# A change to a kernel

A Trainium2 kernel in Tile for eight cores. Each change is traced through the code before it is run; then its result is given, and at the end why.

## The inputs

From the reference program:

~~~python
D_MODEL = 2048
BATCH = 1
SEQ = 512
DEPTH = 2
N_MIXERS = 2
N_SSD_LAYERS = (DEPTH + 1) // 2
N_SB_LAYERS = DEPTH // 2
PLE_DIM = 256
SSD_EXPAND = 2
SSD_D_INNER = SSD_EXPAND * D_MODEL
SSD_HEAD_DIM = 64
SSD_N_HEADS = SSD_D_INNER // SSD_HEAD_DIM
SSD_N_GROUPS = 8
SSD_HEADS_PER_GROUP = SSD_N_HEADS // SSD_N_GROUPS
SSD_D_STATE = 128
SSD_D_CONV = 4
SSD_CHUNK = 128
SSD_CONV_DIM = SSD_D_INNER + 2 * SSD_N_GROUPS * SSD_D_STATE
SSD_IN_DIM = SSD_D_INNER + SSD_CONV_DIM + SSD_N_HEADS
SB_HEAD_DIM = 128
SB_N_HEADS = D_MODEL // SB_HEAD_DIM
SB_WIDTH = SB_N_HEADS * SB_HEAD_DIM
SB_QBLOCK = 128
NORM_EPS = 1e-6
GATED_NORM_EPS = 1e-5
kernel_name = "ssd_stickbreaking_interleaved_ple"
_drawn_inputs = setup_float32
def setup_float32(seed: int = 0) -> dict:
    key = jax.random.key(0)
    ks = jax.random.split(key, 24)
    f32 = jnp.float32
    nrm = lambda k, shape, sc: jax.random.normal(k, shape, f32) * sc
    dt0 = jnp.exp(jax.random.uniform(ks[7], (N_SSD_LAYERS, SSD_N_HEADS), f32)
                  * (math.log(0.1) - math.log(0.001)) + math.log(0.001))
    return {
        "x": nrm(ks[0], (BATCH, SEQ, D_MODEL), 1.0),
        "p": nrm(ks[1], (DEPTH, BATCH, SEQ, PLE_DIM), 1.0),
        "norm_w": 1.0 + nrm(ks[2], (DEPTH, D_MODEL), 0.02),
        "ssd_in_w": nrm(ks[3], (N_SSD_LAYERS, D_MODEL, SSD_IN_DIM), D_MODEL ** -0.5),
        "ssd_conv_w": nrm(ks[4], (N_SSD_LAYERS, SSD_D_CONV, SSD_CONV_DIM), SSD_D_CONV ** -0.5),
        "ssd_conv_b": nrm(ks[5], (N_SSD_LAYERS, SSD_CONV_DIM), 0.02),
        "ssd_dt_bias": dt0 + jnp.log(-jnp.expm1(-dt0)),
        "ssd_a_log": jnp.log(jax.random.uniform(ks[8], (N_SSD_LAYERS, SSD_N_HEADS), f32, 1.0, 16.0)),
        "ssd_d": 1.0 + nrm(ks[9], (N_SSD_LAYERS, SSD_N_HEADS), 0.02),
        "ssd_gnorm_w": 1.0 + nrm(ks[10], (N_SSD_LAYERS, SSD_D_INNER), 0.02),
        "ssd_out_w": nrm(ks[11], (N_SSD_LAYERS, SSD_D_INNER, D_MODEL), SSD_D_INNER ** -0.5),
        "sb_in_w": nrm(ks[12], (N_SB_LAYERS, D_MODEL, 4 * SB_WIDTH), D_MODEL ** -0.5),
        "sb_qn_w": 1.0 + nrm(ks[13], (N_SB_LAYERS, SB_HEAD_DIM), 0.02),
        "sb_kn_w": 1.0 + nrm(ks[14], (N_SB_LAYERS, SB_HEAD_DIM), 0.02),
        "sb_out_w": nrm(ks[15], (N_SB_LAYERS, SB_WIDTH, D_MODEL), SB_WIDTH ** -0.5),
        "ple_norm_w": 1.0 + nrm(ks[16], (DEPTH, D_MODEL), 0.02),
        "ple_gate_w": nrm(ks[17], (DEPTH, D_MODEL, D_MODEL), D_MODEL ** -0.5),
        "ple_proj_w": nrm(ks[18], (DEPTH, PLE_DIM, D_MODEL), 0.5 * PLE_DIM ** -0.5),
    }
def setup_float32(seed=0):
    import zlib
    import numpy as np
    out = dict(_drawn_inputs(seed))
    spreads = {}
    factors = {'ssd_conv_b': 2.789,
     'ssd_d': 5.352,
     'ssd_gnorm_w': 4.082,
     'sb_qn_w': 8.0,
     'sb_kn_w': 8.0,
     'ple_norm_w': 8.0}
    for name, (base, spread) in spreads.items():
        noise = np.random.default_rng([zlib.crc32(name.encode()), seed]).standard_normal(out[name].shape)
        drawn = base * np.exp(spread * noise) if base else spread * noise
        out[name] = __import__('jax').numpy.asarray(drawn.astype(out[name].dtype))
    for name, factor in factors.items():
        out[name] = (out[name] * factor).astype(out[name].dtype)
    return out
def setup_inputs():
    return {k: jnp.asarray(v).astype(jnp.bfloat16) for k, v in setup_float32(0).items()}
~~~

## The kernel

This version passes the check below. Lines that stand in the diff are not repeated here, as marked.

~~~python
from concourse import bass, mybir
from concourse.masks import make_identity
BF = mybir.dt.bfloat16
F32 = mybir.dt.float32
ACT = mybir.ActivationFunctionType
ALU = mybir.AluOpType
GROUPS = [list(range(8))]
NCH = 4
L = 128
D = 2048
KT = 16
EPS = 1e-6
GEPS = 1e-5
def input_shard_spec():
    ax = ("core_a", "core_b", "hbm")
    return {
        "x": (None, None, ax),
        "norm_w": (None, ax),
        "ssd_dt_bias": (None, ax),
        "ssd_a_log": (None, ax),
        "ssd_d": (None, ax),
        "ssd_gnorm_w": (None, ax),
        "ssd_out_w": (None, None, ax),
        "sb_out_w": (None, None, ax),
        "ple_norm_w": (None, ax),
        "ple_gate_w": (None, None, ax),
        "ple_proj_w": (None, None, ax),
    }
def bc_in(ap, n):
    p, m = ap.shape
    return ap.unsqueeze(2).to_broadcast([p, m, n])
def bc_mid(ap, n):
    p, m = ap.shape
    return ap.unsqueeze(1).to_broadcast([p, n, m])
def kernel(tc, ins, outs):
    nc = tc.nc
    ins = {k: v[tuple(slice(None) for _ in v.shape)] for k, v in ins.items()}
    V, S, P, T, SP = nc.vector, nc.scalar, nc.gpsimd, nc.tensor, nc.sync
    pid_sp = nc.sync.partition_id()
    pid_ac = nc.scalar.partition_id()
    x = ins["x"][0]
    in_w = ins["ssd_in_w"][0]
    sb_w = ins["sb_in_w"][0]
    out = outs[0][0]
    P0_cm = tc.tile_pool(name="keep", bufs=1)
    P0 = P0_cm.__enter__()
    work_cm = tc.tile_pool(name="work", bufs=2)
    work = work_cm.__enter__()
    ps_mm_cm = tc.tile_pool(name="psmm", bufs=4, space=bass.MemoryType.PSUM)
    ps_mm = ps_mm_cm.__enter__()
    ps_tp_cm = tc.tile_pool(name="pstp", bufs=2, space=bass.MemoryType.PSUM)
    ps_tp = ps_tp_cm.__enter__()
    ps_sm_cm = tc.tile_pool(name="pssm", bufs=2, space=bass.MemoryType.PSUM)
    ps_sm = ps_sm_cm.__enter__()
    def mm(shape):
        return ps_mm.tile(shape, F32, name="mm", tag="mm")
    def tpp(shape):
# ... lines 58 to 77 stand in the diff
    SL_bf = P0.tile([128, 128], BF, name="SL_bf")
    mats = P0.tile([128, 3, 128], F32, name="mats")
    nhalf = P0.tile([128, 8], F32, name="nhalf")
# ... lines 81 to 146 stand in the diff
    V.memset(mats[:], 1.0)
    V.memset(one_bf[:], 1.0)
    P.affine_select(out=mats[:, 0, :], in_=mats[:, 0, :], pattern=[[1, 128]], compare_op=ALU.is_ge, fill=0.0, base=0, channel_multiplier=-1)
    P.affine_select(out=mats[:, 1, :], in_=mats[:, 1, :], pattern=[[-1, 128]], compare_op=ALU.is_gt, fill=0.0, base=0, channel_multiplier=1)
    tps = tpp([128, 4])
    T.transpose(tps[:], nstage[:], ident[0:4, 0:4])
    V.tensor_copy(cols[:, 0:4], tps[:])
    def tapcol(t, j):
        i = CW + (4 * t + j if j < 4 else 16 + 4 * (j - 4) + t)
# ... lines 156 to 162 stand in the diff
    sems = iter(cc.sems)
    def bcast(dst, src, pat):
        sem = next(sems)
        inc = cc.remote_dma_broadcast_einops(dst, src, remote_sem=sem, repeat=pat)
        cc.wait_inc(sem, inc, acquire=[dst])
    def rstd_of(dst, src, n, scale, eps):
# ... lines 169 to 183 stand in the diff
        r = work.tile([128, 1], F32, name=nm, tag=nm, bufs=4)
        rstd_of(r[:], ssum[:], 1, scale, eps)
        return r
# ... lines 187 to 194 stand in the diff
    tps = tpp([128, 40])
    T.transpose(tps[:], stage[:], ident[0:40, 0:40])
    V.tensor_copy(cols[:, 4:44], tps[:])
    V.tensor_scalar(qk_w[:], cols[:, QN:QN + 1], cols[:, QN + 1:QN + 2], 128.0 ** -0.5, op0=ALU.mult, op1=ALU.mult)
# ... lines 199 to 225 stand in the diff
            V.scalar_tensor_tensor(dv[:, 0, c * 8:(c + 1) * 8], dtp[:, c, :], rx[c][:], rows24[:, 0:8], op0=ALU.mult, op1=ALU.add)
# ... lines 227 to 501 stand in the diff
~~~

## The check

Each version is built for the chip and then run in the instruction-level simulator with its race detector on. The run must end, and the outputs must be finite and agree with the reference within bounds. A version can fail by a data race, a semaphore race, a deadlock, NaN or inf, wrong values, a read of memory that it has not written, or a refusal by the build. The simulator fills memory that was never written with NaN and refuses most reads of bytes that still belong to an earlier tile. Tile gives a tile its slot at its first write; tiles of one tag take their slots in the order in which the code first writes them, while other ready work may be reordered; a deadlock over slots is found when the kernel is built.

## Change 1, to the kernel above

~~~diff
--- before.py
+++ after.py
@@ -58,20 +58,37 @@
         return ps_tp.tile(shape, BF, name="tp", tag="tp")
     def smp(shape):
         return ps_sm.tile(shape, F32, name="sm", tag="sm")
+    def f520(nm):
+        return work.tile([128, 520], F32, name=nm, tag="f520", bufs=5)
+    def b512(nm):
+        return work.tile([128, 512], BF, name=nm, tag="b512", bufs=8)
+    def f256(nm):
+        return work.tile([128, 256], F32, name=nm, tag="f256", bufs=4)
+    def b256(nm):
+        return work.tile([128, 256], BF, name=nm, tag="b256", bufs=5)
+    def heads(ap):
+        return ap.rearrange("p (h d) -> p h d", h=8)
     ygat = [P0.tile([128, 8, 4, L], BF, name=f"ygat{c}") for c in range(NCH)]
     agp = [P0.tile([128, 2, 8, 129], F32, name=f"agp{i}") for i in range(2)]
     agat = [agp[c // 2][:, c % 2] for c in range(NCH)]
-    bgat = [P0.tile([128, 8, 129], F32, name=f"bgat{c}") for c in range(NCH)]
+    bgat = [P0.tile([128, 8, 129], F32, name=f"bgat{c}")[:] for c in range(NCH)]
     ogat = [ygat[c][:, :, 0:2, :] for c in range(NCH)]
     W_out = P0.tile([128, 32, 256], BF, name="W_out")
     W_pr = P0.tile([128, 4, 256], BF, name="W_pr")
+    W_g0 = P0.tile([128, KT, 256], BF, name="W_g0")
+    W_x = P0.tile([128, KT, 512], BF, name="W_x")
+    W_bc = P0.tile([128, 2, KT, 128], BF, name="W_bc")
+    W_z = P0.tile([128, KT, 512], BF, name="W_z")
+    W_dt = P0.tile([128, KT, 8], BF, name="W_dt")
+    W_vg = W_x
+    W_qk = [P0.tile([128, 8, 512], BF, name="W_qk0")[:], W_bc[:].rearrange("p a k c -> p (a k c)").rearrange("p (k c) -> p k c", c=512)]
+    wz = W_z[:].rearrange("p k c -> p (k c)").rearrange("p (a k c) -> p a k c", a=2, c=256)
+    W_so, W_g1 = wz[:, 0], wz[:, 1]
     h = P0.tile([128, NCH, 256], F32, name="h")
+    p_sb = h[:].bitcast(BF).rearrange("p c (l f) -> p (c l) f", l=2)
     xs = P0.tile([128, NCH, 256], BF, name="xs")
     pph = P0.tile([128, 2 * NCH, 256], BF, name="pph")
-    W_g0 = P0.tile([128, KT, 256], BF, name="W_g0")
-    W_qk = [P0.tile([128, 8, 512], BF, name="W_qk0")]
     ident = P0.tile([128, 128], BF, name="ident")
-    identf = P0.tile([128, 128], F32, name="identf")
     one_bf = P0.tile([1, 128], BF, name="one_bf")
     qk_w = P0.tile([128, 1], F32, name="qk_w")
     U_bf = P0.tile([128, 128], BF, name="U_bf")
@@ -81,66 +98,83 @@
     halfc = P0.tile([128, 1], F32, name="halfc")
     cols = P0.tile([128, 64], F32, name="cols")
     rows24 = P0.tile([128, 24], F32, name="rows24")
-    A_cm = tc.tile_pool(name="ssd", bufs=1)
-    A = A_cm.__enter__()
-    W_x = A.tile([128, KT, 512], BF, name="W_x")
-    W_z = A.tile([128, KT, 512], BF, name="W_z")
-    W_b = A.tile([128, KT, 128], BF, name="W_b")
-    W_c = A.tile([128, KT, 128], BF, name="W_c")
-    W_dt = A.tile([128, KT, 8], BF, name="W_dt")
-    rb = A.tile([128, 512], F32, name="rb")
-    xpre = A.tile([128, 6, 515], BF, name="xpre")
-    dec = [A.tile([128, 8, 128], BF, name=f"dec{c}") for c in range(NCH)]
-    stf = A.tile([128, 512], F32, name="stf")
-    stage = A.tile([40, 128], BF, name="stage")
-    nstage = A.tile([4, 128], BF, name="nstage")
-    p_sb = h[:].bitcast(BF).rearrange("p c (l f) -> p (c l) f", l=2)
-    srow = A.tile([1, 24], BF, name="srow")
+    diagD = P0.tile([128, 4, 128], BF, name="diagD")
+    rb = P0.tile([128, 512], F32, name="rb")
+    xpre = P0.tile([128, 6, 259], BF, name="xpre")
+    dec = [P0.tile([128, 8, 128], BF, name=f"dec{c}") for c in range(NCH)]
+    stf = P0.tile([128, 512], F32, name="stf")
+    stage = P0.tile([40, 128], BF, name="stage")
+    nstage = P0.tile([4, 128], BF, name="nstage")
+    srow = P0.tile([1, 24], BF, name="srow")
+    dt = P0.tile([128, NCH * 8], F32, name="dt")
+    adt = P0.tile([128, NCH * 8], F32, name="adt")
+    ex = P0.tile([128, 3, NCH * 8], F32, name="ex")
+    dv = P0.tile([128, 4, NCH * 8], F32, name="dv")
+    ea = P0.tile([128, 8], F32, name="ea")
+    kT = P0.tile([128, 2, 512], BF, name="kT")
+    vv = P0.tile([128, NCH, 256], BF, name="vv")
+    order_cm = tc.manual_schedule(engines={mybir.EngineType.PE, mybir.EngineType.SP})
+    order_cm.__enter__()
     sbv = sb_w.rearrange("(k p) (j c) -> p k j c", p=128, j=4)
     cw, cb = ins["ssd_conv_w"][0], ins["ssd_conv_b"]
     NW0, NW1, PN, GN, CW, CB, QN = 0, 2, 4, 8, 12, 36, 42
     def row(c0, n):
         return stage[c0 - 4:c0 - 4 + n, :]
+    def load_x(q):
+        return SP.dma_start(
+            out=W_x[:, :, q * 256:(q + 1) * 256],
+            in_=in_w[:, bass.ds(pid_sp * 512 + 4096 + q * 256, 256)].rearrange("(k p) c -> p k c", p=128),
+        )
     SP.dma_start(out=xs[:], in_=x.rearrange("(c p) f -> p c f", p=128))
     S.dma_start(out=nstage[:], in_=ins["norm_w"].rearrange("l (k p) -> (l k) p", p=128))
     P.dma_start(out=srow[:, 0:8], in_=ins["ssd_dt_bias"])
     P.dma_start(out=srow[:, 8:16], in_=ins["ssd_a_log"])
     P.dma_start(out=srow[:, 16:24], in_=ins["ssd_d"])
-    SP.dma_start(out=W_b[:], in_=in_w[:, bass.ds(pid_sp * 128 + 8192, 128)].rearrange("(k p) c -> p k c", p=128))
+    SP.dma_start(out=row(PN, 4), in_=ins["ple_norm_w"].rearrange("l (k p) -> (l k) p", p=128))
+    SP.dma_start(out=row(GN, 4), in_=ins["ssd_gnorm_w"][0].rearrange("(k p) -> k p", p=128))
     for t in range(4):
         S.dma_start(out=row(CW + 4 * t, 4), in_=cw[t, bass.ds(pid_ac * 512, 512)].rearrange("(k p) -> k p", p=128))
     S.dma_start(out=row(CW + 16, 4), in_=cw[:, bass.ds(pid_ac * 128 + 4096, 128)])
     S.dma_start(out=row(CW + 20, 4), in_=cw[:, bass.ds(pid_ac * 128 + 5120, 128)])
-    SP.dma_start(out=W_c[:], in_=in_w[:, bass.ds(pid_sp * 128 + 9216, 128)].rearrange("(k p) c -> p k c", p=128))
-    S.dma_start(out=row(CB, 4), in_=cb[0, bass.ds(pid_ac * 512, 512)].rearrange("(k p) -> k p", p=128))
-    S.dma_start(out=row(CB + 4, 1), in_=cb[:, bass.ds(pid_ac * 128 + 4096, 128)])
-    S.dma_start(out=row(CB + 5, 1), in_=cb[:, bass.ds(pid_ac * 128 + 5120, 128)])
-    P.dma_start(out=row(PN, 4), in_=ins["ple_norm_w"].rearrange("l (k p) -> (l k) p", p=128))
-    P.dma_start(out=row(GN, 4), in_=ins["ssd_gnorm_w"][0].rearrange("(k p) -> k p", p=128))
-    P.dma_start(out=row(QN, 1), in_=ins["sb_qn_w"])
-    P.dma_start(out=row(QN + 1, 1), in_=ins["sb_kn_w"])
-    SP.dma_start(out=W_dt[:], in_=in_w[:, bass.ds(pid_sp * 8 + 10240, 8)].rearrange("(k p) c -> p k c", p=128))
-    for q in range(2):
-        SP.dma_start(
-            out=W_x[:, :, q * 256:(q + 1) * 256],
-            in_=in_w[:, bass.ds(pid_sp * 512 + 4096 + q * 256, 256)].rearrange("(k p) c -> p k c", p=128),
-        )
-    for q in range(2):
-        SP.dma_start(
-            out=W_z[:, q * 8:(q + 1) * 8, :],
-            in_=in_w[q * 1024:(q + 1) * 1024, bass.ds(pid_sp * 512, 512)].rearrange("(k p) c -> p k c", p=128),
-        )
-    for q in range(4):
-        SP.dma_start(
-            out=W_out[:, q * 8:(q + 1) * 8, :],
-            in_=ins["ssd_out_w"][0, q * 1024:(q + 1) * 1024, :].rearrange("(k p) c -> p k c", p=128),
-        )
-    SP.dma_start(out=W_pr[:], in_=ins["ple_proj_w"].rearrange("l (k p) c -> p (l k) c", p=128))
-    SP.dma_start(out=p_sb, in_=ins["p"].rearrange("l b (c q) f -> q (l b c) f", q=128))
-    for q in range(2):
-        SP.dma_start(out=W_g0[:, q * 8:(q + 1) * 8, :], in_=ins["ple_gate_w"][0, q * 1024:(q + 1) * 1024, :].rearrange("(k p) c -> p k c", p=128))
-    for j in range(2):
-        SP.dma_start(out=W_qk[0][:, :, j * 256:(j + 1) * 256], in_=sbv[:, 0:8, j, bass.ds(pid_sp * 256, 256)])
+    SP.dma_start(out=row(QN, 1), in_=ins["sb_qn_w"])
+    SP.dma_start(out=row(QN + 1, 1), in_=ins["sb_kn_w"])
+    SP.dma_start(out=row(CB, 4), in_=cb[0, bass.ds(pid_sp * 512, 512)].rearrange("(k p) -> k p", p=128))
+    SP.dma_start(out=row(CB + 4, 1), in_=cb[:, bass.ds(pid_sp * 128 + 4096, 128)])
+    SP.dma_start(out=row(CB + 5, 1), in_=cb[:, bass.ds(pid_sp * 128 + 5120, 128)])
+    load_x(0)
+    def load_rest(after):
+        d = SP.dma_start(out=W_dt[:], in_=in_w[:, bass.ds(pid_sp * 8 + 10240, 8)].rearrange("(k p) c -> p k c", p=128))
+        tc.add_manual_dep(d.ins, after.ins.name, mybir.DependencyInfo(mybir.DependencyClass.Sync, mybir.DependencyReason.DATA), reason="the gathers go first")
+        load_x(1)
+        for i in range(2):
+            SP.dma_start(out=W_bc[:, i], in_=in_w[:, bass.ds(pid_sp * 128 + 8192 + 1024 * i, 128)].rearrange("(k p) c -> p k c", p=128))
+        for q in range(2):
+            SP.dma_start(
+                out=W_z[:, q * 8:(q + 1) * 8, :],
+                in_=in_w[q * 1024:(q + 1) * 1024, bass.ds(pid_sp * 512, 512)].rearrange("(k p) c -> p k c", p=128),
+            )
+        for q in range(4):
+            SP.dma_start(
+                out=W_out[:, q * 8:(q + 1) * 8, :],
+                in_=ins["ssd_out_w"][0, q * 1024:(q + 1) * 1024, :].rearrange("(k p) c -> p k c", p=128),
+            )
+        SP.dma_start(out=W_pr[:], in_=ins["ple_proj_w"].rearrange("l (k p) c -> p (l k) c", p=128))
+        SP.dma_start(out=p_sb, in_=ins["p"].rearrange("l b (c q) f -> q (l b c) f", q=128))
+        for q in range(2):
+            SP.dma_start(out=W_g0[:, q * 8:(q + 1) * 8, :], in_=ins["ple_gate_w"][0, q * 1024:(q + 1) * 1024, :].rearrange("(k p) c -> p k c", p=128))
+        for j in range(2):
+            SP.dma_start(out=W_qk[0][:, :, j * 256:(j + 1) * 256], in_=sbv[:, 0:8, j, bass.ds(pid_sp * 256, 256)])
+    def load_vg():
+        for j in range(2):
+            SP.dma_start(out=W_vg[:, :, j * 256:(j + 1) * 256], in_=sbv[:, :, 2 + j, bass.ds(pid_sp * 256, 256)])
+    def load_k():
+        for j in range(2):
+            SP.dma_start(out=W_qk[1][:, :, j * 256:(j + 1) * 256], in_=sbv[:, 8:16, j, bass.ds(pid_sp * 256, 256)])
+    def load_tail():
+        for q in range(2):
+            SP.dma_start(out=W_so[:, q * 8:(q + 1) * 8, :], in_=ins["sb_out_w"][0, q * 1024:(q + 1) * 1024, :].rearrange("(k p) c -> p k c", p=128))
+        for q in range(2):
+            SP.dma_start(out=W_g1[:, q * 8:(q + 1) * 8, :], in_=ins["ple_gate_w"][1, q * 1024:(q + 1) * 1024, :].rearrange("(k p) c -> p k c", p=128))
     make_identity(nc, ident[:])
     V.memset(nhalf[:], -0.5)
     V.memset(halfc[:], 0.5)
@@ -156,7 +190,7 @@
         return cols[:, i:i + 1]
     cc_cm = tc.collective(
         replica_groups=GROUPS,
-        shared_outs=[t[:] for t in (*ygat, *agp, *bgat)],
+        shared_outs=[t[:] for t in (*ygat, *agp)] + bgat,
         sems=7 * NCH,
     )
     cc = cc_cm.__enter__()
@@ -169,15 +203,19 @@
         m = work.tile([128, 8], F32, name="rst", tag="rst", bufs=4)
         V.tensor_scalar(m[:, 0:n], src, scale, eps, op0=ALU.mult, op1=ALU.add)
         P.tensor_tensor(out=dst, in0=m[:, 0:n], in1=nhalf[:, 0:n], op=ALU.pow)
-    def send(src, sq, wcol, gat):
+    def send_pay(src, sq, wcol):
         pay = work.tile([128, 129], F32, name="pay", tag="pay", bufs=4)
-        junk = work.tile([128, 256], BF, name="junk4", tag="junk4")
+        junk = b256("junk")
         pt = tpp([128, 2, 128])
         for j in range(2):
             T.transpose(pt[:, j, :], src[:, j * 128:(j + 1) * 128], ident[:])
         S.activation(junk[:], sq, ACT.Square, accum_out=pay[:, 128:129])
-        V.tensor_tensor(pay[:, 0:128].bitcast(BF).rearrange("p (j t) -> p j t", j=2), pt[:], bc_in(cols[:, wcol:wcol + 2], 128), op=ALU.mult)
+        last = V.tensor_tensor(pay[:, 0:128].bitcast(BF).rearrange("p (j t) -> p j t", j=2), pt[:], bc_in(cols[:, wcol:wcol + 2], 128), op=ALU.mult)
+        return pay, last
+    def send(src, sq, wcol, gat):
+        pay, last = send_pay(src, sq, wcol)
         bcast(gat, pay[:], "R p f -> S p R f")
+        return last
     def recv_rstd(c, gat, scale, eps, nm):
         ssum = work.tile([128, 1], F32, name="ssum", tag="ssum")
         V.tensor_reduce(ssum[:], gat[c][:, :, 128:129].rearrange("p r o -> p (r o)"), axis=mybir.AxisListType.X, op=ALU.add)
@@ -187,8 +225,8 @@
     def hview(gat, c, kk):
         return gat[c][:, kk // 2, (kk % 2) * 64:(kk % 2) * 64 + 64].bitcast(BF)
     for c in range(NCH):
-        send(xs[:, c, :], xs[:, c, :], NW0, agat[c])
-    V.tensor_copy(identf[:], ident[:])
+        last = send(xs[:, c, :], xs[:, c, :], NW0, agat[c])
+    load_rest(last)
     V.tensor_copy(U_bf[:], mats[:, 0, :])
     V.tensor_copy(SL_bf[:], mats[:, 1, :])
     V.memset(xpre[:, :, 0:3], 0.0)
@@ -199,27 +237,23 @@
     rps = smp([128, 24])
     T.matmul(rps[:], lhsT=one_bf[:], rhs=srow[:], start=True, stop=True)
     V.tensor_copy(rows24[:], rps[:])
-    WA_cm = tc.tile_pool(name="ssdwork", bufs=2)
-    WA = WA_cm.__enter__()
+    for j in range(4):
+        P.tensor_tensor(out=diagD[:, j, :].rearrange("p (a d) -> p a d", a=2), in0=ident[:].rearrange("p (a d) -> p a d", a=2), in1=bc_in(rows24[:, 16 + 2 * j:18 + 2 * j], 64), op=ALU.mult)
     rx = []
-    for c in range(NCH):
+    def norm_rows(c):
         r = recv_rstd(c, agat, 1.0 / D, EPS, "rx")
         rx.append(r)
-        dg = work.tile([128, 128], F32, name="dg", tag="dg")
-        V.tensor_scalar(dg[:], identf[:], r[:], None, op0=ALU.mult)
+        dg = work.tile([128, 129], F32, name="dg", tag="pay", bufs=4)
+        V.tensor_scalar(dg[:, 0:128], ident[:], r[:], None, op0=ALU.mult)
         ps = smp([128, 128])
-        T.matmul(ps[:], lhsT=mats[:, 2, :], rhs=dg[:], start=True, stop=True)
+        T.matmul(ps[:], lhsT=mats[:, 2, :], rhs=dg[:, 0:128], start=True, stop=True)
         S.activation(rb[:, c * L:(c + 1) * L], ps[:], ACT.Copy)
     exp_box = []
     def after_exp(ins_):
         tc.add_manual_dep(ins_.ins, exp_box[-1].ins.name, mybir.DependencyInfo(mybir.DependencyClass.NoSync, mybir.DependencyReason.DATA), reason="act table order")
         return ins_
-    dt = A.tile([128, NCH * 8], F32, name="dt")
-    adt = A.tile([128, NCH * 8], F32, name="adt")
-    ex = A.tile([128, 3, NCH * 8], F32, name="ex")
     def decays():
         dtp = smp([128, NCH, 8])
-        dv = A.tile([128, 4, NCH * 8], F32, name="dv")
         for c in range(NCH):
             for k in range(KT):
                 T.matmul(dtp[:, c, :], lhsT=hview(agat, c, k), rhs=W_dt[:, k, :], start=(k == 0), stop=(k == KT - 1))
@@ -227,275 +261,361 @@
         S.activation(dv[:, 1, :], dv[:, 0, :], ACT.Abs)
         S.activation(dv[:, 2, :], dv[:, 1, :], ACT.Exp, scale=-1.0)
         S.activation(dv[:, 3, :], dv[:, 2, :], ACT.Ln, bias=1.0)
-        ea = A.tile([128, 8], F32, name="ea")
         S.activation(ea[:], rows24[:, 8:16], ACT.Exp)
         V.scalar_tensor_tensor(dt[:], dv[:, 0, :], 0.0, dv[:, 3, :], op0=ALU.max, op1=ALU.add)
         V.scalar_tensor_tensor(adt[:].rearrange("p (c h) -> p c h", c=NCH), dt[:].rearrange("p (c h) -> p c h", c=NCH), -1.0, bc_mid(ea[:], NCH), op0=ALU.mult, op1=ALU.mult)
+    def decay_cols():
         exs = smp([128, 3, NCH * 8])
         for i in range(3):
             T.matmul(exs[:, i, :], lhsT=mats[:, i, :], rhs=adt[:], start=True, stop=True)
         S.activation(ex[:], exs[:], ACT.Exp)
-        for c in range(NCH):
-            rh = WA.tile([128, 8, 128], BF, name="rh", tag="rh", bufs=1)
-            V.tensor_tensor(rh[:], bc_mid(U_bf[:], 8), bc_in(adt[:, c * 8:(c + 1) * 8], 128), op=ALU.mult)
-            for q in range(2):
-                sg = smp([128, 4, 128])
-                T.matmul(sg[:], lhsT=SL_bf[:], rhs=rh[:, q * 4:(q + 1) * 4, :], start=True, stop=True)
-                last = S.activation(dec[c][:, q * 4:(q + 1) * 4, :], sg[:], ACT.Exp)
+    def decay_mat(c):
+        rh = f520("rh")[:].bitcast(BF)[:, 0:1024]
+        rh3 = heads(rh)
+        (V if c % 2 else P).tensor_tensor(out=rh3, in0=bc_mid(U_bf[:], 8), in1=bc_in(adt[:, c * 8:(c + 1) * 8], 128), op=ALU.mult)
+        for q in range(2):
+            sg = smp([128, 4, 128])
+            T.matmul(sg[:], lhsT=SL_bf[:], rhs=rh3[:, q * 4:(q + 1) * 4, :], start=True, stop=True)
+            last = S.activation(dec[c][:, q * 4:(q + 1) * 4, :], sg[:], ACT.Exp)
         exp_box.append(last)
     xbc = {}
     zs = {}
     accs = {}
-    def xproj(hf, js):
+    def xproj(hf, j):
         t0 = hf * 256
         if hf not in xbc:
-            xbc[hf] = A.tile([128, 6, 256], BF, name="xbc", tag="xbc", bufs=2)
-        for j in js:
-            ps = mm([128, 256])
-            for k in range(KT):
-                w = W_x[:, k, j * 128:(j + 1) * 128] if j < 4 else (W_b if j == 4 else W_c)[:, k, :]
-                T.matmul(ps[:], lhsT=w, rhs=agp[hf][:, :, k // 2, (k % 2) * 64:(k % 2) * 64 + 64].bitcast(BF), start=(k == 0), stop=(k == KT - 1))
-            V.tensor_tensor(xpre[:, j, 3 + t0:3 + t0 + 256], ps[:], rb[:, t0:t0 + 256], op=ALU.mult)
-            acc = WA.tile([128, 256], F32, name="cacc", tag="cacc", bufs=3)
-            V.tensor_scalar(acc[:], xpre[:, j, 3 + t0:3 + t0 + 256], tapcol(3, j), cols[:, CB + j:CB + j + 1], op0=ALU.mult, op1=ALU.add)
-            for t in range(3):
-                V.scalar_tensor_tensor(acc[:], xpre[:, j, t0 + t:t0 + t + 256], tapcol(t, j), acc[:], op0=ALU.mult, op1=ALU.add)
-            accs[hf, j] = acc
-    def silus(hf, js):
-        for j in js:
-            after_exp(S.activation(xbc[hf][:, j, :], accs[hf, j][:], ACT.Silu))
+            xbc[hf] = work.tile([128, 6, 256], BF, name="xbc", tag="xbc", bufs=2)
+        ps = mm([128, 256])
+        for k in range(KT):
+            w = W_x[:, k, j * 128:(j + 1) * 128] if j < 4 else W_bc[:, j - 4, k, :]
+            T.matmul(ps[:], lhsT=w, rhs=agp[hf][:, :, k // 2, (k % 2) * 64:(k % 2) * 64 + 64].bitcast(BF), start=(k == 0), stop=(k == KT - 1))
+        if hf == 1:
+            V.tensor_copy(xpre[:, j, 0:3], xpre[:, j, 256:259])
+        V.tensor_tensor(xpre[:, j, 3:259], ps[:], rb[:, t0:t0 + 256], op=ALU.mult)
+        acc = f256("acc")
+        S.activation(acc[:], xpre[:, j, 3:259], ACT.Identity, scale=tapcol(3, j), bias=cols[:, CB + j:CB + j + 1])
+        for t in range(3):
+            V.scalar_tensor_tensor(acc[:], xpre[:, j, t:t + 256], tapcol(t, j), acc[:], op0=ALU.mult, op1=ALU.add)
+        accs[hf, j] = acc
+    def silu(hf, j):
+        after_exp(S.activation(xbc[hf][:, j, :], accs[hf, j][:], ACT.Silu))
     def zproj(c):
         ps = mm([128, 512])
         for k in range(KT):
             T.matmul(ps[:], lhsT=hview(agat, c, k), rhs=W_z[:, k, :], start=(k == 0), stop=(k == KT - 1))
-        z = A.tile([128, 512], BF, name="zs", tag="zs", bufs=2)
+        z = b512("z")
         after_exp(S.activation(z[:], ps[:], ACT.Silu, scale=rx[c][:]))
         zs[c] = z
-    def embed():
-        for lc in range(2 * NCH):
-            pp_ = tpp([128, 2, 128])
-            for j in range(2):
-                T.transpose(pp_[:, j, :], p_sb[:, lc, j * 128:(j + 1) * 128], ident[:])
-            pT = work.tile([128, 2, 128], BF, name="pT", tag="pT")
-            V.tensor_copy(pT[:], pp_[:])
-            ps = smp([128, 256])
-            for j in range(2):
-                T.matmul(ps[:], lhsT=pT[:, j, :], rhs=W_pr[:, (lc // NCH) * 2 + j, :], start=(j == 0), stop=(j == 1))
-            S.activation(pph[:, lc, :], ps[:], ACT.Copy, scale=0.5)
+    def embed(lc):
+        pp_ = tpp([128, 2, 128])
+        for j in range(2):
+            T.transpose(pp_[:, j, :], p_sb[:, lc, j * 128:(j + 1) * 128], ident[:])
+        pT = b256("pT")
+        S.activation(pT[:].rearrange("p (j t) -> p j t", j=2), pp_[:], ACT.Copy)
+        yield
+        ps = smp([128, 256])
+        for j in range(2):
+            T.matmul(ps[:], lhsT=pT[:, j * 128:(j + 1) * 128], rhs=W_pr[:, (lc // NCH) * 2 + j, :], start=(j == 0), stop=(j == 1))
+        S.activation(pph[:, lc, :], ps[:], ACT.Copy, scale=0.5)
+        yield
+    stb = {}
     def scan_chunk(c):
         hf, o = c // 2, (c % 2) * 128
         xb = xbc[hf]
         dt_c = dt[:, c * 8:(c + 1) * 8]
+        sp = smp([128, 128])
+        T.matmul(sp[:], lhsT=xb[:, 4, o:o + 128], rhs=xb[:, 5, o:o + 128], start=True, stop=True)
         pt = tpp([128, 5, 128])
         for j in range(5):
             T.transpose(pt[:, j, :], xb[:, j, o:o + 128], ident[:])
-        ptx = pt[:, 0:4, :].rearrange("p j (a d) -> p (j a) d", a=2)
-        xdt = WA.tile([128, 8, 64], BF, name="xdt", tag="xdt")
-        V.tensor_tensor(xdt[:], ptx, bc_in(dt_c, 64), op=ALU.mult)
-        xd = WA.tile([128, 8, 64], BF, name="xd", tag="xd", bufs=1)
-        V.tensor_tensor(xd[:], ptx, bc_in(rows24[:, 16:24], 64), op=ALU.mult)
-        sp = smp([128, 128])
-        T.matmul(sp[:], lhsT=xb[:, 4, o:o + 128], rhs=xb[:, 5, o:o + 128], start=True, stop=True)
-        sm_ = WA.tile([128, 128], BF, name="scm", tag="scm")
-        V.tensor_tensor(sm_[:], sp[:], U_bf[:], op=ALU.mult)
+        scm = b256("scm")
+        V.tensor_tensor(scm[:, 0:128], sp[:], U_bf[:], op=ALU.mult)
         M = dec[c]
-        V.tensor_tensor(M[:], dec[c][:], bc_mid(sm_[:], 8), op=ALU.mult)
+        V.tensor_tensor(M[:], dec[c][:], bc_mid(scm[:, 0:128], 8), op=ALU.mult)
+        xdt = b512("xdt")
+        V.tensor_tensor(heads(xdt[:]), pt[:, 0:4, :].rearrange("p j (a d) -> p (j a) d", a=2), bc_in(dt_c, 64), op=ALU.mult)
+        if c < NCH - 1:
+            Bt = b256("Bt")
+            S.activation(Bt[:, 0:128], pt[:, 4, :], ACT.Copy)
+            xde = b512("xde")
+            P.tensor_tensor(out=heads(xde[:]), in0=heads(xdt[:]), in1=bc_in(ex[:, 1, c * 8:(c + 1) * 8], 64), op=ALU.mult)
+        yield
         yd = mm([128, 512])
-        T.matmul(yd[:], lhsT=ident[:], rhs=xd[:].rearrange("p h d -> p (h d)"), start=True, stop=False, skip_group_check=True)
+        for j in range(4):
+            T.matmul(yd[:, j * 128:(j + 1) * 128], lhsT=xb[:, j, o:o + 128], rhs=diagD[:, j, :], start=(j == 0), stop=False, skip_group_check=True)
         for hh in range(8):
-            T.matmul(yd[:, hh * 64:(hh + 1) * 64], lhsT=M[:, hh, :], rhs=xdt[:, hh, :], start=False, stop=(hh == 7), skip_group_check=True)
-        y = WA.tile([128, 512], F32, name="y", tag="y")
+            T.matmul(yd[:, hh * 64:(hh + 1) * 64], lhsT=M[:, hh, :], rhs=xdt[:, hh * 64:(hh + 1) * 64], start=False, stop=(hh == 7), skip_group_check=True)
+        y = b512("y")
         if c > 0:
             yo = mm([128, 512])
             T.matmul(yo[:], lhsT=xb[:, 5, o:o + 128], rhs=stb[c][:], start=True, stop=True)
-            t1 = y[:].rearrange("p (h d) -> p h d", h=8)
-            V.tensor_tensor(t1, yo[:].rearrange("p (h d) -> p h d", h=8), bc_in(ex[:, 0, c * 8:(c + 1) * 8], 64), op=ALU.mult)
-            V.tensor_tensor(y[:], y[:], yd[:], op=ALU.add)
-            V.tensor_tensor(y[:], y[:], zs[c][:], op=ALU.mult)
+            t1 = f520("t1")[:, 0:512]
+            V.tensor_tensor(heads(t1), heads(yo[:]), bc_in(ex[:, 0, c * 8:(c + 1) * 8], 64), op=ALU.mult)
+            V.tensor_tensor(t1, t1, yd[:], op=ALU.add)
+            V.tensor_tensor(y[:], t1, zs[c][:], op=ALU.mult)
         else:
             V.tensor_tensor(y[:], yd[:], zs[c][:], op=ALU.mult)
+        yn = b512("yn")
+        gss = work.tile([128, 1], F32, name="gss", tag="gss")
+        S.activation(yn[:], y[:], ACT.Square, accum_out=gss[:])
+        rg = work.tile([128, 1], F32, name="rg", tag="rg")
+        rstd_of(rg[:], gss[:], 1, 1.0 / 512, GEPS)
+        V.tensor_scalar(yn[:], y[:], rg[:], None, op0=ALU.mult)
+        yield
         if c < NCH - 1:
-            Bt = WA.tile([128, 128], BF, name="Bt", tag="Bt")
-            S.activation(Bt[:], pt[:, 4, :], ACT.Copy)
-            xde = WA.tile([128, 8, 64], BF, name="xde", tag="xde", bufs=1)
-            V.tensor_tensor(xde[:], xdt[:], bc_in(ex[:, 1, c * 8:(c + 1) * 8], 64), op=ALU.mult)
+            if c > 0:
+                P.tensor_tensor(out=heads(stf[:]), in0=heads(stf[:]), in1=bc_in(ex[:, 2, c * 8:(c + 1) * 8], 64), op=ALU.mult)
             cs = mm([128, 512])
-            T.matmul(cs[:], lhsT=Bt[:], rhs=xde[:].rearrange("p h d -> p (h d)"), start=True, stop=True)
+            T.matmul(cs[:], lhsT=Bt[:, 0:128], rhs=xde[:], start=True, stop=True)
+            nb = b512("stb")
             if c == 0:
+                S.activation(nb[:], cs[:], ACT.Copy)
                 V.tensor_copy(stf[:], cs[:])
             else:
-                V.tensor_tensor(stf[:].rearrange("p (h d) -> p h d", h=8), stf[:].rearrange("p (h d) -> p h d", h=8), bc_in(ex[:, 2, c * 8:(c + 1) * 8], 64), op=ALU.mult)
                 V.tensor_tensor(stf[:], stf[:], cs[:], op=ALU.add)
-            nb = WA.tile([128, 512], BF, name="stb", tag="stb")
-            S.activation(nb[:], stf[:], ACT.Copy)
+                S.activation(nb[:], stf[:], ACT.Copy)
             stb[c + 1] = nb
-        yn = WA.tile([128, 512], BF, name="yn", tag="yn", bufs=1)
-        gss = WA.tile([128, 1], F32, name="gss", tag="gss")
-        S.activation(yn[:], y[:], ACT.Square, accum_out=gss[:])
-        rg = WA.tile([128, 1], F32, name="rg", tag="rg")
-        rstd_of(rg[:], gss[:], 1, 1.0 / 512, GEPS)
-        V.tensor_scalar(yn[:], y[:], rg[:], None, op0=ALU.mult)
+        yield
         pt2 = tpp([128, 4, 128])
         for j in range(4):
             T.transpose(pt2[:, j, :], yn[:, j * 128:(j + 1) * 128], ident[:])
-        yp = WA.tile([128, 4, 128], BF, name="yp", tag="yp")
-        V.tensor_tensor(yp[:], pt2[:], bc_in(cols[:, GN:GN + 4], 128), op=ALU.mult)
-        bcast(ygat[c][:], yp[:], "R p b t -> S p R b t")
-    stb = {}
+        yp = b512("yp")[:].rearrange("p (j t) -> p j t", j=4)
+        V.tensor_tensor(yp, pt2[:], bc_in(cols[:, GN:GN + 4], 128), op=ALU.mult)
+        bcast(ygat[c][:], yp, "R p b t -> S p R b t")
+        yield
     def send_h(c, wcol, gat):
-        hb = work.tile([128, 256], BF, name="hb", tag="hb")
+        hb = b256("hb")
         V.tensor_copy(hb[:], h[:, c, :])
-        send(hb[:], h[:, c, :], wcol, gat[c][:] if not isinstance(gat[c], bass.AP) else gat[c])
+        yield
+        send(hb[:], h[:, c, :], wcol, gat[c])
+        yield
     def out_proj0(c):
         ps = mm([128, 256])
         for kk in range(32):
             T.matmul(ps[:], lhsT=ygat[c][:, kk // 4, kk % 4, :], rhs=W_out[:, kk, :], start=(kk == 0), stop=(kk == 31))
         V.tensor_tensor(h[:, c, :], ps[:], xs[:, c, :], op=ALU.add)
-        send_h(c, PN, agat)
+        yield from send_h(c, PN, agat)
     def gate(c, layer, W_g):
         rh = recv_rstd(c, agat, 4.0 / D, 4.0 * EPS, "rgate")
         ps = mm([128, 256])
         for kk in range(KT):
             T.matmul(ps[:], lhsT=hview(agat, c, kk), rhs=W_g[:, kk, :], start=(kk == 0), stop=(kk == KT - 1))
-        th = work.tile([128, 256], F32, name="th", tag="th")
+        th = f256("th")
         after_exp(S.activation(th[:], ps[:], ACT.Tanh, scale=rh[:]))
         V.scalar_tensor_tensor(th[:], th[:], 1.0, pph[:, layer * NCH + c, :], op0=ALU.add, op1=ALU.mult)
         return th
     def gate0(c):
         th = gate(c, 0, W_g0)
         V.tensor_tensor(h[:, c, :], h[:, c, :], th[:], op=ALU.add)
-        send_h(c, NW1, bgat)
-    xproj(0, (4, 5))
-    decays()
-    silus(0, (4, 5))
-    for j in range(4):
-        xproj(0, (j,))
-        silus(0, (j,))
-    zproj(0)
-    zproj(1)
-    scan_chunk(0)
-    scan_chunk(1)
-    for j in (4, 5, 0, 1, 2, 3):
-        xproj(1, (j,))
-        silus(1, (j,))
-    zproj(2)
-    zproj(3)
-    embed()
-    scan_chunk(2)
-    out_proj0(0)
-    scan_chunk(3)
-    out_proj0(1)
-    WA_cm.__exit__(None, None, None)
-    A_cm.__exit__(None, None, None)
-    B_cm = tc.tile_pool(name="sb", bufs=1, reuse_waits="tile")
-    B = B_cm.__enter__()
-    W_qk.append(B.tile([128, 8, 512], BF, name="W_qk1"))
-    W_vg = B.tile([128, KT, 512], BF, name="W_vg")
-    W_so = B.tile([128, KT, 256], BF, name="W_so")
-    W_g1 = B.tile([128, KT, 256], BF, name="W_g1")
-    kT = B.tile([128, 2, 512], BF, name="kT")
-    vv = B.tile([128, NCH, 256], BF, name="vv")
-    for j in range(2):
-        SP.dma_start(out=W_qk[1][:, :, j * 256:(j + 1) * 256], in_=sbv[:, 8:16, j, bass.ds(pid_sp * 256, 256)])
-    for j in range(2):
-        SP.dma_start(out=W_vg[:, :, j * 256:(j + 1) * 256], in_=sbv[:, :, 2 + j, bass.ds(pid_sp * 256, 256)])
-    SP.dma_start(out=W_so[:], in_=ins["sb_out_w"][0].rearrange("(k p) c -> p k c", p=128))
-    SP.dma_start(out=W_g1[:], in_=ins["ple_gate_w"][1].rearrange("(k p) c -> p k c", p=128))
-    qTs, gss_ = {}, {}
+        yield from send_h(c, NW1, bgat)
+    qTs, gsl = {}, {}
     def in_proj1(c):
         r = recv_rstd(c, bgat, 1.0 / D, EPS, "rsb")
         qk = mm([128, 512])
+        for kk in range(KT):
+            T.matmul(qk[:], lhsT=hview(bgat, c, kk), rhs=W_qk[kk // 8][:, kk % 8, :], start=(kk == 0), stop=(kk == KT - 1))
+        ss4 = work.tile([128, 4], F32, name="ss4", tag="ss4")
+        junk = b512("junk5")
+        for i in range(4):
+            S.activation(junk[:, i * 128:(i + 1) * 128], qk[:, i * 128:(i + 1) * 128], ACT.Square, scale=r[:], accum_out=ss4[:, i:i + 1])
+        r4 = work.tile([128, 4], F32, name="r4", tag="r4")
+        rstd_of(r4[:], ss4[:], 4, 1.0 / 128, EPS)
+        V.tensor_scalar(r4[:], r4[:], r[:], None, op0=ALU.mult)
+        qkn = b512("qkn")
+        V.tensor_tensor(qkn[:].rearrange("p (i d) -> p i d", i=4), qk[:].rearrange("p (i d) -> p i d", i=4), bc_in(r4[:], 128), op=ALU.mult)
+        yield
         vg = mm([128, 512])
         for kk in range(KT):
-            T.matmul(qk[:], lhsT=hview(bgat, c, kk), rhs=W_qk[kk // 8][:, kk % 8, :], start=(kk == 0), stop=(kk == KT - 1))
-        for kk in range(KT):
             T.matmul(vg[:], lhsT=hview(bgat, c, kk), rhs=W_vg[:, kk, :], start=(kk == 0), stop=(kk == KT - 1))
-        ss4 = B.tile([128, 4], F32, name="ss4", tag="ss4", bufs=2)
-        junk = B.tile([128, 128], BF, name="junk5", tag="junk5", bufs=2)
-        for i in range(4):
-            S.activation(junk[:], qk[:, i * 128:(i + 1) * 128], ACT.Square, scale=r[:], accum_out=ss4[:, i:i + 1])
-        r4 = B.tile([128, 4], F32, name="r4", tag="r4", bufs=2)
-        rstd_of(r4[:], ss4[:], 4, 1.0 / 128, EPS)
-        V.tensor_scalar(r4[:], r4[:], r[:], None, op0=ALU.mult)
-        qkn = B.tile([128, 4, 128], BF, name="qkn", tag="qkn", bufs=2)
-        V.tensor_tensor(qkn[:], qk[:].rearrange("p (i d) -> p i d", i=4), bc_in(r4[:], 128), op=ALU.mult)
+        S.activation(vv[:, c, :], vg[:, 0:256], ACT.Copy, scale=r[:])
+        gs = f256("gs")
+        S.activation(gs[:], vg[:, 256:512], ACT.Silu, scale=r[:])
+        gsl[c] = gs
+        yield
         pt = tpp([128, 4, 128])
         for i in range(4):
-            T.transpose(pt[:, i, :], qkn[:, i, :], ident[:])
-        qT = B.tile([128, 2, 128], BF, name="qT", tag="qT", bufs=2)
-        V.tensor_scalar(qT[:], pt[:, 0:2, :], qk_w[:], None, op0=ALU.mult)
+            T.transpose(pt[:, i, :], qkn[:, i * 128:(i + 1) * 128], ident[:])
+        qT = b256("qT")
+        V.tensor_scalar(qT[:].rearrange("p (i t) -> p i t", i=2), pt[:, 0:2, :], qk_w[:], None, op0=ALU.mult)
         V.tensor_copy(kT[:, :, c * L:(c + 1) * L], pt[:, 2:4, :])
         qTs[c] = qT
-        S.activation(vv[:, c, :], vg[:, 0:256], ACT.Copy, scale=r[:])
-        gs = B.tile([128, 256], F32, name="gs", tag="gs", bufs=2)
-        S.activation(gs[:], vg[:, 256:512], ACT.Silu, scale=r[:])
-        gss_[c] = gs
+        yield
     def attend(c):
         Wd = (c + 1) * L
         po = smp([128, 256])
+        atts = []
         for hd in range(2):
             sc = mm([128, 512])
-            T.matmul(sc[:, 0:Wd], lhsT=qTs[c][:, hd, :], rhs=kT[:, hd, 0:Wd], start=True, stop=True)
-            th = B.tile([128, 512], F32, name="ath", tag="ath", bufs=2)
+            T.matmul(sc[:, 0:Wd], lhsT=qTs[c][:, hd * 128:(hd + 1) * 128], rhs=kT[:, hd, 0:Wd], start=True, stop=True)
+            th = f520("ath")
             S.activation(th[:, 0:Wd], sc[:, 0:Wd], ACT.Tanh, scale=0.5)
             P.affine_select(out=th[:, Wd - 128:Wd], in_=th[:, Wd - 128:Wd], pattern=[[-1, 128]], compare_op=ALU.is_gt, fill=-1.0, base=0, channel_multiplier=1)
-            om = B.tile([128, 512], F32, name="om", tag="om", bufs=2)
+            om = f520("om")
             V.tensor_scalar(om[:, 0:Wd], th[:, 0:Wd], -1.0, 1.0, op0=ALU.mult, op1=ALU.add)
-            cp = B.tile([128, 520], F32, name="cp", tag="cp", bufs=2)
-            V.memset(cp[:, Wd:Wd + 1], 1.0)
-            V.tensor_tensor_scan(cp[:, 0:Wd][:, ::-1], om[:, 0:Wd][:, ::-1], halfc[:].to_broadcast([128, Wd]), 1.0, op0=ALU.mult, op1=ALU.mult)
-            att = B.tile([128, 512], BF, name="att", tag="att", bufs=2)
-            V.scalar_tensor_tensor(att[:, 0:Wd], th[:, 0:Wd], 1.0, cp[:, 1:Wd + 1], op0=ALU.add, op1=ALU.mult)
+            V.memset(om[:, Wd:Wd + 1], 1.0)
+            V.tensor_tensor_scan(om[:, 0:Wd][:, ::-1], om[:, 0:Wd][:, ::-1], halfc[:].to_broadcast([128, Wd]), 1.0, op0=ALU.mult, op1=ALU.mult)
+            att = b512("att")
+            V.scalar_tensor_tensor(att[:, 0:Wd], th[:, 0:Wd], 1.0, om[:, 1:Wd + 1], op0=ALU.add, op1=ALU.mult)
+            atts.append(att)
+        yield
+        aTs = []
+        for hd in range(2):
             pt = tpp([128, 4, 128])
             for b in range(c + 1):
-                T.transpose(pt[:, b, :], att[:, b * 128:(b + 1) * 128], ident[:])
-            aT = B.tile([128, 4, 128], BF, name="aT", tag="aT", bufs=2)
+                T.transpose(pt[:, b, :], atts[hd][:, b * 128:(b + 1) * 128], ident[:])
+            aT = b512("aT")[:].rearrange("p (b t) -> p b t", b=4)
             S.activation(aT[:, 0:c + 1, :], pt[:, 0:c + 1, :], ACT.Copy, scale=0.5)
+            aTs.append(aT)
+            yield
+        for hd in range(2):
             for b in range(c + 1):
-                T.matmul(po[:, hd * 128:(hd + 1) * 128], lhsT=aT[:, b, :], rhs=vv[:, b, hd * 128:(hd + 1) * 128], start=(b == 0), stop=(b == c))
-        og = B.tile([128, 256], BF, name="og", tag="og", bufs=2)
-        V.tensor_tensor(og[:], po[:], gss_[c][:], op=ALU.mult)
+                T.matmul(po[:, hd * 128:(hd + 1) * 128], lhsT=aTs[hd][:, b, :], rhs=vv[:, b, hd * 128:(hd + 1) * 128], start=(b == 0), stop=(b == c))
+        og = b256("og")
+        V.tensor_tensor(og[:], po[:], gsl[c][:], op=ALU.mult)
+        yield
         pt = tpp([128, 2, 128])
         for j in range(2):
             T.transpose(pt[:, j, :], og[:, j * 128:(j + 1) * 128], ident[:])
-        op_ = B.tile([128, 2, 128], BF, name="opay", tag="opay", bufs=2)
-        V.tensor_copy(op_[:], pt[:])
-        bcast(ogat[c], op_[:], "R p b t -> S p R b t")
+        op_ = b256("opay")[:].rearrange("p (j t) -> p j t", j=2)
+        V.tensor_copy(op_, pt[:])
+        bcast(ogat[c], op_, "R p b t -> S p R b t")
+        yield
     def out_proj1(c):
         ps = mm([128, 256])
         for kk in range(KT):
             T.matmul(ps[:], lhsT=ogat[c][:, kk // 2, kk % 2, :], rhs=W_so[:, kk, :], start=(kk == 0), stop=(kk == KT - 1))
         V.tensor_tensor(h[:, c, :], h[:, c, :], ps[:], op=ALU.add)
-        send_h(c, PN + 2, agat)
+        yield from send_h(c, PN + 2, agat)
     def gate1(c):
         th = gate(c, 1, W_g1)
-        fp = B.tile([128, 128], F32, name="fp", tag="fp", bufs=2)
-        V.tensor_tensor(fp[:].bitcast(BF), h[:, c, :], th[:], op=ALU.add)
+        fp = work.tile([128, 129], F32, name="fp", tag="pay", bufs=4)[:, 0:128]
+        V.tensor_tensor(fp.bitcast(BF), h[:, c, :], th[:], op=ALU.add)
         dst = bgat[c][:, :, 0:128]
-        bcast(dst, fp[:], "R p f -> S p R f")
+        bcast(dst, fp, "R p f -> S p R f")
         SP.dma_start(out=out[c * L:(c + 1) * L, :].rearrange("p (r f) -> p r f", r=8), in_=dst.bitcast(BF))
-    gate0(0)
-    out_proj0(2)
-    gate0(1)
-    in_proj1(0)
-    out_proj0(3)
-    gate0(2)
-    attend(0)
-    in_proj1(1)
-    gate0(3)
-    attend(1)
-    in_proj1(2)
-    out_proj1(0)
-    attend(2)
-    in_proj1(3)
-    out_proj1(1)
-    gate1(0)
-    attend(3)
-    out_proj1(2)
-    gate1(1)
-    out_proj1(3)
-    gate1(2)
-    gate1(3)
+        yield
+    def xz(hf, j):
+        xproj(hf, j)
+        silu(hf, j)
+    sc = [None] * NCH
+    o0, g0, i1, at, o1, g1 = ([f(c) for c in range(NCH)] for f in (out_proj0, gate0, in_proj1, attend, out_proj1, gate1))
+    em = [embed(lc) for lc in range(2 * NCH)]
+    def start_scan(c):
+        sc[c] = scan_chunk(c)
+        next(sc[c])
+    norm_rows(0)
+    norm_rows(1)
+    xproj(0, 0)
+    xproj(0, 1)
+    norm_rows(2)
+    norm_rows(3)
+    decays()
+    xproj(0, 2)
+    decay_cols()
+    decay_mat(0)
+    decay_mat(1)
+    xproj(0, 3)
+    decay_mat(2)
+    decay_mat(3)
+    for j in range(4):
+        silu(0, j)
+    xz(0, 4)
+    xz(0, 5)
+    zproj(0)
+    start_scan(0)
+    start_scan(1)
+    zproj(1)
+    next(sc[0])
+    next(sc[0])
+    xz(1, 0)
+    next(sc[1])
+    next(sc[1])
+    xz(1, 1)
+    next(sc[0])
+    xz(1, 2)
+    next(sc[1])
+    xz(1, 3)
+    load_vg()
+    xz(1, 4)
+    xz(1, 5)
+    load_k()
+    for lc in range(2 * NCH):
+        next(em[lc])
+        if lc:
+            next(em[lc - 1])
+    next(em[7])
+    next(o0[0])
+    zproj(2)
+    next(o0[0])
+    start_scan(2)
+    start_scan(3)
+    next(o0[1])
+    next(sc[2])
+    next(sc[2])
+    next(o0[1])
+    zproj(3)
+    load_tail()
+    next(g0[0])
+    next(sc[3])
+    next(sc[3])
+    next(sc[2])
+    next(g0[0])
+    next(g0[1])
+    next(sc[3])
+    next(g0[1])
+    next(i1[0])
+    next(i1[0])
+    next(o0[2])
+    next(i1[0])
+    next(o0[2])
+    next(at[0])
+    next(o0[3])
+    next(o0[3])
+    next(i1[1])
+    next(at[0])
+    next(at[0])
+    next(g0[2])
+    next(at[0])
+    next(i1[1])
+    next(at[0])
+    next(g0[2])
+    next(g0[3])
+    next(i1[1])
+    next(g0[3])
+    next(i1[2])
+    next(at[1])
+    next(i1[2])
+    next(at[1])
+    next(at[1])
+    next(i1[3])
+    next(at[1])
+    next(i1[2])
+    next(at[1])
+    next(at[2])
+    next(i1[3])
+    next(i1[3])
+    next(at[3])
+    next(o1[0])
+    next(o1[0])
+    next(at[2])
+    next(at[2])
+    next(o1[1])
+    next(at[2])
+    next(o1[1])
+    next(at[3])
+    next(at[3])
+    next(at[2])
+    next(at[3])
+    next(g1[0])
+    next(at[3])
+    next(g1[1])
+    next(o1[2])
+    next(o1[2])
+    next(o1[3])
+    next(o1[3])
+    next(g1[2])
+    next(g1[3])
+    order_cm.__exit__(None, None, None)
     cc_cm.__exit__(None, None, None)
-    for cm in (B_cm, ps_sm_cm, ps_tp_cm, ps_mm_cm, work_cm, P0_cm):
+    for cm in (ps_sm_cm, ps_tp_cm, ps_mm_cm, work_cm, P0_cm):
         cm.__exit__(None, None, None)
~~~

### Trace

1. The diff in order.
 - Helpers `f520` (5 slots), `b512` (8), `f256` (4), `b256` (5) and `heads` replace the per-name tags.
 - All weights move into `P0`. `W_vg` aliases `W_x`, `W_qk[1]` aliases `W_bc`, `W_so`/`W_g1` alias `W_z`, and `p_sb` still aliases `h`.
 - `xpre` shrinks to 259 columns, `identf` goes, `diagD` arrives.
 - `manual_schedule` fixes PE and SP to written order. Loads are regrouped, `load_rest` behind a manual Sync dependency.
 - `send` is split, `dg` uses tag `pay`, and `norm_rows`/`decay_cols`/`decay_mat` are split out.
 - Scan: D goes through `diagD`, `y` is BF, `xde` and the `stf` scaling run on GpSimd.
 - embed, projections, gates and attention become generators. `om` is scanned in place. A long `next` list sets the order.

2. Space. `P0` in bytes per partition, padded to 32: `ygat` 32768, `agp` 16512, `bgat` 16512, `W_out` 16384, `W_pr` 2048, `W_g0` 8192, `W_x` 16384, `W_bc` 8192, `W_z` 16384, `W_dt` 256, `W_qk0` 8192, `h` 4096, `xs` 2048, `pph` 4096; that is 152064. The small tiles from `ident` to `rows24` add 3008, `diagD` 1024, `rb` 2048, `xpre` 3136, `dec` 8192, `stf` 2048, `stage` to `ea` 1760, `kT` and `vv` 4096: 177376. `work`: 10400 + 8192 + 4096 + 2560 + `pay` 2176 + `xbc` 6144 + small 832 = 34400. Total 211776. The Trainium skill gives about 208 KiB usable, 212992. The old layout by the same count is 114368 + 69664 + 19584 + 8896 = 212512 and it built. The new sum is 736 lower, so it fits. PSUM stays 4 + 2 + 2 = 8 banks.

3. Aliased weights: is any overwritten before its last read? `load_vg()` stands after `xz(1, 3)`, and `j` of 4 and 5 read `W_bc`. `load_k()` stands after `xz(1, 5)`. `load_tail()` stands after `zproj(3)`. Sizes: `W_bc` 2·16·128 = 4096 = 8·512; `W_z` 8192 = 2·16·256. `p_sb` is read by the first stage of all eight `embed`s before `next(o0[0])` writes `h`. Each reload is traced after the old readers and before the new ones, so Tile orders both sides.

4. First reads. `xproj(0,0)` and `(0,1)` need `W_x` columns 0:256, written by `load_x(0)`; `load_x(1)` in `load_rest` precedes `xproj(0,2)`. `rb[:,0:256]` is written by `norm_rows(0)` and `(1)`, before `xproj(0,0)`. `rx` gets four entries in order before `decays`. Stage rows: 0–3 PN, 4–7 GN, 8–31 CW, 32–37 CB, 38–39 QN; all 40 are loaded. The SP dependency waits on `last`, whose inputs are loaded earlier, so SP cannot block itself.

5. `xpre`: half 0 writes 3:259 with 0:3 zeroed, and reads `t:t + 256`. Half 1 first does `V.tensor_copy(xpre[:, j, 0:3], xpre[:, j, 256:259])`, tokens 253–255, then overwrites 3:259. Copy source and destination are disjoint, and half 0's tap reads and the ACT Identity read come earlier in the trace. The window is right.

6. `diagD`: column f of block j holds D of head 2j + f//64 on the diagonal, so the product gives D·x. Only `j == 0` has `start=True` and it covers 128 columns; do blocks 1–3 add to stale data? The Trainium skill says a first matmul clears the bits of the whole 2 KiB bank on the written quadrants, so blocks 1–3 overwrite and set, and the eight head matmuls accumulate. Closed by `start=(j == 0)` and PE order.

7. Do the generators reach their data? Scan has 4 stages: sc[0] and sc[1] get start plus three, sc[2] and sc[3] likewise. `stb[1]` is set at sc[0] stage 3 before sc[1] stage 2; `stb[3]` at sc[2] stage 3 before sc[3] stage 2, which also follows `zproj(3)`. attend has 5 stages and each gets five; in_proj1 three; out_proj0, gate0, out_proj1 two; gate1 one. `i1[2]` stage 3 precedes `at[2]` stage 1, and `i1[3]` stage 3 precedes `at[3]`. Each `g0[c]` follows `o0[c]` stage 2, each `i1[c]` follows `g0[c]` stage 2, each `o1[c]` follows `at[c]` stage 5, and each `g1[c]` follows `o1[c]` stage 2. No read is traced before its broadcast.

8. With PE order fixed, can a slot wait for a release that comes later? `b512` as a ring of 8: z0, xdt0, xde0, xdt1, xde1, z1, y0, yn0 fill it. stb1 takes z0 (read by y0), y1 xdt0, yn1 xde0 (read by cs0), stb2 xdt1, yp0 xde1, yp1 z1. Middle: z2 y0, xdt2 yn0, xde2 stb1, xdt3 y1, y2 yn1, yn2 stb2, stb3 yp0, z3 yp1, y3 z2, yn3 xdt2, yp2 xde2, yp3 xdt3. Late: at[1]'s second aT takes qkn1, transposed in `i1[1]` stage 3 earlier; at[3]'s second aT takes qkn3, transposed already. Every old reader is earlier in the code.

9. `f256`: four accs are held until `silu(0, 0..3)`, and the fifth acc comes after them. Then th0, th1, gs0, th2, gs1, th3, gs2, gs3: gs2 takes gs0, read at `at[0]` stage 4 earlier; gate1's four th follow `at[3]` stage 4. `b256`: Bt2 is read in sc[2] stage 3 before `g0[0]`'s junk takes its slot; qT3's slot goes to `o1[1]`'s junk after `at[3]` stage 1. `f520` needs four of five per attend. `dg` and `fp` in `pay` are read at once. `po` takes its bank at its first matmul in stage 4. PSUM tiles are drained in the stage that fills them. The written order is therefore itself a valid schedule.

10. Remote overwrites: can a peer write `agat[c]` while it is still read here? A peer's second send needs `ygat[c]` from this core, which depends on `xbc` for all six j, `zproj(c)` and `dt`, hence all reads. `ogat[c]` needs this core's `gate0`, hence `out_proj0(c)`. The third `agat[c]` write needs this core's `ogat[c]`, after `gate0(c)`. gate1's `bgat[c]` write needs this core's `o1` send, after both qk and vg through qT and gs. Broadcasts: 7·4 = 28, equal to `sems=7 * NCH`. These chains are data, not timing.

11. Operands. New GpSimd ops (`diagD`, `rh`, `xde`, `stf`) touch SBUF only; `xde` reads `xdt`, not PSUM. Vector ops have at most one PSUM input (`t1` with `yd`, `y` with `zs`). `om` is 520 wide and `om[:, Wd]` reaches 512, so it is inside; the reversed scan reads and writes the same element, and the memset cell lies outside it. `scan`'s product and `att`'s shift by one are unchanged.

12. Values: `y` and its square sum now see one bf16 rounding, and `diagD` holds D values that were bf16 already. The relative error is about 2^-9 on data that was rounded to bf16 in `yn` anyway.

13. Forecast: no fault found. The riskiest access is the aliased reload of `W_x` by `load_vg()`, closed by its place after `xz(1, 3)`; next comes slot order under fixed PE order, closed by steps 8 and 9. The remaining doubt is `manual_schedule` and where the collective waits sit.

Verdict before the run: it passes the check (chance of passing: 79 in 100).

### Result

The version passed the check.

## Why change 1 passed

A near version read memory that it had not written, or went out of bounds:

~~~text
concourse.bass_interp.WorkerFailure: Worker process crashed during simulation: 1 (exit code 1), 2 (exit code 1), 3 (exit code 1), 4 (exit code 1), 5 (exit code 1), 6 (exit code 1), 7 (exit code 1), 8 (exit code 1)
Worker 1 raised RuntimeError: Attempt to read data for sbuf tensor stf_151 (id: 44) accessed memory that's uninitialized
(The other workers' errors are in this exception's `raised`, and on stderr.)
~~~

From that version to this one:

~~~diff
--- before.py
+++ after.py
@@ -340,6 +340,4 @@
             xde = b512("xde")
             P.tensor_tensor(out=heads(xde[:]), in0=heads(xdt[:]), in1=bc_in(ex[:, 1, c * 8:(c + 1) * 8], 64), op=ALU.mult)
-            if c > 0:
-                P.tensor_tensor(out=heads(stf[:]), in0=heads(stf[:]), in1=bc_in(ex[:, 2, c * 8:(c + 1) * 8], 64), op=ALU.mult)
         yield
         yd = mm([128, 512])
@@ -366,4 +364,6 @@
         yield
         if c < NCH - 1:
+            if c > 0:
+                P.tensor_tensor(out=heads(stf[:]), in0=heads(stf[:]), in1=bc_in(ex[:, 2, c * 8:(c + 1) * 8], 64), op=ALU.mult)
             cs = mm([128, 512])
             T.matmul(cs[:], lhsT=Bt[:, 0:128], rhs=xde[:], start=True, stop=True)
~~~

The easiest break is the running state `stf`, read in one generator and first written in another. `start_scan(0)` and `start_scan(1)` both run stage 1 before either scan reaches stage 3. The first write of `stf` is `V.tensor_copy(stf[:], cs[:])`, in stage 3 of `scan_chunk(0)`.

The near version scaled `stf` under `if c > 0:` in stage 1. Thus `start_scan(1)` traced a read and write of `stf` before any write of it. Tile orders accesses as traced, so no dependency could put the later `tensor_copy` first. The message agrees: "sbuf tensor stf_151 ... accessed memory that's uninitialized". It names the tensor, not the instruction; the moved `P.tensor_tensor` is the only difference, so it is the reader.

Here the scaling stands after the second `yield`, just before `cs = mm([128, 512])`. The list calls `next(sc[0])` twice before the two `next(sc[1])`, so chunk 0's copy is traced first. Chunk 2 then scales what chunk 1's add left, and each decay is applied once, right before its addition. The rule comes from the code's trace order and the stated check on unwritten memory. The simulator pass settles nothing about the chip.

The trace in hindsight. The forecast was right. Step 7 came nearest to deciding it: it set out that each scan has four stages and that stage 3 of chunk 0 precedes stage 2 of chunk 1, but it followed `stb` and broadcasts, not `stf`. Step 11 touched `stf` only for engine legality, so the access the near version got wrong was never closed, and step 13 named the `W_x` reload as the riskiest instead. The recounts of space (211776 against 212512 before) and of the `b512` ring hold. The result settles, for the simulator and the build, the doubt about `manual_schedule` and the collective waits, which rested on unprinted builder behaviour.

To carry over. When a sequential loop is cut into generators whose stages interleave, trace each carried buffer, such as a running state, from its first write through the actual `next` order, and check that every read-modify-write stands in a stage traced after it.
